# A change to a kernel

A Trainium2 kernel in Tile. Each change is traced through the code before it is run; then its result is given, and at the end why.

## The inputs

From the reference program:

~~~python
D_MODEL = 1024
BATCH = 1
SEQ = 512
DEPTH = 2
N_MIXERS = 2
N_HEADS = 16
HEAD_DIM = 64
ATTN_WIDTH = N_HEADS * HEAD_DIM
A_KV_HEADS = 2
A_WINDOW = 128
B_KV_HEADS = 2
CMP_BLOCK = 32
CMP_STRIDE = 16
CMP_HIDDEN = 256
SEL_BLOCK = 64
SEL_TOPK = 16
SEL_LOCAL = 2
B_WINDOW = 512
REL_BUCKETS = 32
REL_MAX_DIST = 1024
D_FF = -(-(8 * D_MODEL) // (3 * 256)) * 256
BLOCK_Q = 128
SEL_QCHUNK = 64
RMS_EPS = 1e-6
NEG_INF = -1e30
FORCE_SCORE = 1e6
N_A_LAYERS = (DEPTH + 1) // 2
N_B_LAYERS = DEPTH // 2
A_QKV_WIDTH = ATTN_WIDTH + 2 * A_KV_HEADS * HEAD_DIM
B_IN_WIDTH = ATTN_WIDTH + 6 * B_KV_HEADS * HEAD_DIM + 3 * N_HEADS
kernel_name = 'hybrid_swa_sink_nsa_trunk'
_drawn_inputs = setup_inputs
def setup_inputs(seed: int = 0) -> dict:
    key = jax.random.key(seed)
    ks = jax.random.split(key, 18)
    f32 = jnp.float32
    def nrm(k, shape, scale):
        return jax.random.normal(k, shape, f32) * scale
    res_scale = (2 * DEPTH) ** -0.5
    return {
        'x': nrm(ks[0], (BATCH, SEQ, D_MODEL), 1.0),
        'rel_table': nrm(ks[1], (REL_BUCKETS, N_HEADS), 0.5),
        'attn_norm': 1.0 + nrm(ks[2], (DEPTH, D_MODEL), 0.05),
        'ffn_norm': 1.0 + nrm(ks[3], (DEPTH, D_MODEL), 0.05),
        'final_norm': 1.0 + nrm(ks[4], (D_MODEL,), 0.05),
        'a_w_qkv': nrm(ks[5], (N_A_LAYERS, D_MODEL, A_QKV_WIDTH), D_MODEL ** -0.5),
        'a_b_qkv': nrm(ks[6], (N_A_LAYERS, A_QKV_WIDTH), 0.02),
        'a_sinks': nrm(ks[7], (N_A_LAYERS, N_HEADS), 1.0),
        'a_w_o': nrm(ks[8], (N_A_LAYERS, ATTN_WIDTH, D_MODEL), ATTN_WIDTH ** -0.5 * res_scale),
        'a_b_o': nrm(ks[9], (N_A_LAYERS, D_MODEL), 0.02),
        'b_w_in': nrm(ks[10], (N_B_LAYERS, D_MODEL, B_IN_WIDTH), D_MODEL ** -0.5),
        'b_cmp_pos': nrm(ks[11], (N_B_LAYERS, 2, CMP_BLOCK, HEAD_DIM), 0.1),
        'b_cmp_w1': nrm(ks[12], (N_B_LAYERS, 2, CMP_BLOCK * HEAD_DIM, CMP_HIDDEN), (CMP_BLOCK * HEAD_DIM) ** -0.5),
        'b_cmp_w2': nrm(ks[13], (N_B_LAYERS, 2, CMP_HIDDEN, HEAD_DIM), CMP_HIDDEN ** -0.5),
        'b_w_o': nrm(ks[14], (N_B_LAYERS, ATTN_WIDTH, D_MODEL), ATTN_WIDTH ** -0.5 * res_scale),
        'ffn_w_gu': nrm(ks[15], (DEPTH, D_MODEL, 2 * D_FF), D_MODEL ** -0.5),
        'ffn_w_down': nrm(ks[16], (DEPTH, D_FF, D_MODEL), D_FF ** -0.5 * res_scale),
    }
def setup_inputs(seed=0):
    import zlib
    import numpy as np
    out = dict(_drawn_inputs(seed))
    spreads = {}
    factors = {'attn_norm': 4.902, 'a_b_qkv': 5.56, 'a_sinks': 8.0, 'b_cmp_pos': 4.373}
    for name, (base, spread) in spreads.items():
        noise = np.random.default_rng([zlib.crc32(name.encode()), seed]).standard_normal(out[name].shape)
        drawn = base * np.exp(spread * noise) if base else spread * noise
        out[name] = jnp.asarray(drawn.astype(out[name].dtype))
    for name, factor in factors.items():
        out[name] = (out[name] * factor).astype(out[name].dtype)
    return out
~~~

## The kernel

This version passes the check below. Parts that the changes do not touch are left out, as marked.

~~~python
import heapq
import numpy as np
import concourse.bass as bass
import concourse.tile as tile
from concourse import mybir
from concourse._compat import with_exitstack
F32 = mybir.dt.float32
F32R = mybir.dt.float32r
AF = mybir.ActivationFunctionType
ALU = mybir.AluOpType
AX = mybir.AxisListType
PSUM = bass.MemoryType.PSUM
P = 128
T = 512
D = 1024
KT = D // P
H = 16
DH = 64
DFF = 2816
NF = DFF // P
NQ = T // P
NPLAIN = 4
GP = 3
TH = T // 2
NEG = -1e30
BIG = 3.0e38
EPS = 1e-6
NCMP = 31
BUCKET_STARTS = [*range(17), 21, 27, 35, 46, 59, 77, 99, 128, 166, 216, 280, 363, 470]
NB = 32
RVB = 640
RVA = 384
NOP = 39
NT = 6
NPT = 2
NW = 3
NWL = 4
NRAW = 3
NBIAS = 3
BANKS = {"mm": 1, "S": 3, "PT": 2, "O": 2}
OFFS = 60
OFFA = 150
OFFB = 450
OFFL = 50
PLACE = 300
ROUNDS = 6
SPEEDS = ((337.0, 1480.0), (310.0, 1650.0), (285.0, 1850.0))
PLANS = (((285.0, 1850.0), 1.04), ((270.0, 2000.0), 1.02), ((300.0, 1700.0), 1.03))
TRIALS, NOISE = 6, 0.05
ENGINES = ("sp", "pe", "act", "dve", "pool")
UNEVEN = ("sp", "pe", "act", "pool", "dve")
IDLE, WINDOW = 2000.0, 5000.0
SLOT, TABLE_LOAD = 150.0, 1280.0
WOK = 6
def f32(ap):
    return ap.bitcast(F32)
class Steps:
    def __init__(self, **kw):
        self.__dict__.update(kw)
class Op:
    __slots__ = ("eng", "call", "cost", "preds", "after", "index", "span", "succs", "prio", "tiles", "table", "bytes", "port", "late", "first")
class Transfers:
    def __init__(self):
        self.coming, self.queues, self.now = [], {e: [] for e in ENGINES}, 0.0
    def add(self, at, op, alone):
        heapq.heappush(self.coming, (at, op.index, op, alone))
    def until(self, now, events):
        ended = []
        while True:
            active = [q for q in self.queues.values() if q]
            end = self.now + min(q[0][0] for q in active) * len(active) if active else float("inf")
            if self.coming and self.coming[0][0] <= min(end, now):
                at, _, op, alone = heapq.heappop(self.coming)
                self.pass_to(max(at, self.now), active)
                self.queues[op.eng].append([alone, op])
            elif active and end <= now:
                self.pass_to(end, active)
                ended += [(q.pop(0)[1], end) for q in active if q[0][0] <= 1e-6]
# ... lines 79 to 84 left out
    def pass_to(self, time, active):
        for q in active:
            q[0][0] -= (time - self.now) / len(active)
        self.now = time
class Rules:
    def __init__(self):
        self.busy = {e: 0.0 for e in ENGINES}
        self.port = {"dve": (0.0, 0), "pool": (0.0, 0)}
        self.uneven, self.issued, self.gaps = False, False, [(-WINDOW, 0.0)]
    def follows(self, now):
        return (self.uneven or self.issued) and now - self.busy["pool"] < 300.0
    def engines(self, now):
        return UNEVEN if self.follows(now) else ENGINES
    def held(self, op, now):
        if op.eng == "dve" and op.port:
            until, kind = self.port["pool"]
            return until if op.port >= kind else 0.0
        if op.eng == "pool":
            until, kind = self.port["dve"]
            return until if kind >= op.port else 0.0
        return 0.0
    def cost(self, op, now, noise):
        cost = op.cost * (noise if op.eng != "pe" else 1.0)
        if op.eng == "pool":
            self.uneven, self.issued = self.follows(now), op.bytes > 0
            self.port["pool"] = now + (880.0 if op.bytes else cost), op.port
        elif op.eng == "dve" and op.port:
            self.port["dve"] = now + cost, op.port
        elif op.eng == "pe":
            since = self.busy["pe"]
            if now > since + 20.0:
                self.gaps.append((since, now))
            while self.gaps and self.gaps[0][1] < now - WINDOW:
                self.gaps.pop(0)
            if sum(b - max(a, now - WINDOW) for a, b in self.gaps) > IDLE:
                cost *= 2.0
        return cost
class Scheduler:
    LATENCY = {"pe": dict(dve=197.0, act=197.0), "act": dict(dve=135.0, pe=260.0, pool=210.0, act=142.0),
               "dve": dict(act=130.0, pe=256.0, pool=203.0, dve=127.0),
               "pool": dict(pe=135.0, act=75.0, dve=100.0, pool=96.0), "sp": {}}
    TABLE = {"Exp": 1, "Tanh": 1, "Sqrt": 2, "Silu": 3}
    def __init__(self):
        self.ops, self.tiles, self.tags, self.seen, self.offset, self.first = [], {}, {}, {}, 0, False
    def tile(self, pool, shape, dtype, tag, name, bufs):
        t = pool.tile(list(shape), dtype, tag=tag, name=name, bufs=bufs)
        n = t.tensor.name
        self.tiles[n] = tag
        self.tags[tag] = bufs
        return t
    def engine(self, name, eng):
        return Steps(**{m: self.method(name, eng, m) for m in (
            "matmul transpose activation copy tensor_tensor tensor_sub tensor_scalar scalar_tensor_tensor tensor_reduce "
            "tensor_tensor_reduce tensor_copy reciprocal memset dma_start").split() if hasattr(eng, m)})
    @staticmethod
    def region(ap):
        n, dims = ap.tensor.name, [tuple(d) for d in ap.ap]
        space = str(ap.space)
        if bass.MemoryType.PSUM in space:
            return n, (0, 1, 0, 1)
        if bass.MemoryType.DRAM in space:
            lo = ap.offset + sum((c - 1) * st for st, c in dims if st < 0)
            return n, (0, 1, lo, lo + sum((c - 1) * abs(st) for st, c in dims) + 1)
        pitch = int(np.prod(list(ap.tensor.shape)[1:]))
        p0, f0 = divmod(ap.offset, pitch)
        lo = f0 + sum((c - 1) * st for st, c in dims[1:] if st < 0)
        return n, (p0, p0 + dims[0][1], lo, lo + sum((c - 1) * abs(st) for st, c in dims[1:]) + 1)
    def method(self, name, eng, m):
        def record(*args, **kw):
            reads = list(args) + [v for k, v in kw.items() if k not in ("out", "accum_out")]
            writes = [kw["out"] if "out" in kw else reads.pop(0)] + [kw[k] for k in ("accum_out",) if k in kw]
            reads = [x for x in reads if isinstance(x, bass.AP)]
            self.add(name, m, lambda: getattr(eng, m)(*args, **kw), writes, reads, args, kw)
        return record
    def add(self, name, m, call, writes, reads, args, kw):
        op = Op()
        op.eng, op.call, op.preds, op.succs, op.bytes, op.table, op.late = name, call, {}, [], 0, 0, 0.0
        op.prio = len(self.ops) + self.offset
        op.first = self.first
        n = int(np.prod([c for _, c in writes[0].ap][1:]))
        psum = any(bass.MemoryType.PSUM in str(x.space) for x in writes + reads)
        parts = writes[0].ap[0][1]
        rows = sum(int(np.prod([c for _, c in x.ap][1:])) > 1 and bass.MemoryType.PSUM not in str(x.space) for x in reads)
        if name == "pool":
            op.port = 1 if rows else 2
        else:
            op.port = 0 if name != "dve" else 1 if rows > 1 else 2 if (
                rows == 1 and not psum and m in ("tensor_scalar", "tensor_copy")) else 0
        if name == "pe":
            f4 = 1 if m == "transpose" or "float32r" in str(reads[0].dtype) else 4
            op.cost = max(n * f4 * 0.449 + 4.5, 109.0)
        elif m == "dma_start" and name != "pool":
            op.bytes = (7.2 if writes[0].tensor.name.startswith("biasA") else 4) * int(
                np.prod([c for _, c in writes[0].ap])) + 25000
            op.cost, op.late = (475.0, 0.0) if name == "sp" else (330.0, 900.0 if parts == DH or self.first else 3300.0)
        elif name == "act":
            extra = sum(isinstance(kw.get(k), bass.AP) for k in ("bias", "scale", "accum_out"))
            op.cost = n * 0.83 + 93.0 * (1 + extra) - (40.0 if psum else 0.0) + (118.0 if parts == DH else 0.0)
            if m == "activation":
                op.table = self.TABLE.get(args[2].name, 0)
        elif name == "dve":
            if m == "reciprocal":
                op.cost = n * 6.2 + 65.0
            elif m == "tensor_reduce":
                op.cost = int(np.prod([c for _, c in reads[0].ap][1:])) * 1.04 + 130.0
            elif m == "memset" or (m in ("tensor_scalar", "tensor_copy") and not psum):
                op.cost = n * 0.52 + 130.0 + 80.0 * (len(args) > 2 and isinstance(args[2], bass.AP))
            else:
                op.cost = n * 1.04 + 70.0 + (60.0 if m == "scalar_tensor_tensor" else 0.0) + (
                    110.0 if parts < P and n > 100 else 0.0) + (63.0 if isinstance(kw.get("scalar"), bass.AP) else 0.0)
        elif name == "pool":
            if m == "dma_start":
                op.bytes = 6.6 * int(np.prod([c for _, c in writes[0].ap])) + 25000
                op.cost, op.port, op.late = 620.0, 2, 900.0
            elif m == "tensor_tensor":
                op.cost = n * 2.1 + 150.0
            else:
                op.cost = n * 0.83 + 162.0 + 82.0 * sum(isinstance(x, bass.AP) for x in args[2:4])
        op.tiles = {}
        for aps, write in ((writes, True), (reads, False)):
            for ap in aps:
                t, box = self.region(ap)
                past = self.seen.setdefault(t, ([], []))
                for w in (0, 1) if write else (0,):
                    for o, q in past[w]:
                        if o is not op and q[0] < box[1] and box[0] < q[1] and q[2] < box[3] and box[2] < q[3]:
                            op.preds[o] = True
                if t in self.tiles:
                    op.tiles[t] = True
        for aps, w in ((writes, 0), (reads, 1)):
            for ap in aps:
                t, box = self.region(ap)
                self.seen[t][w].append((op, box))
        self.ops.append(op)
    def issue(self):
        ops = self.ops
        for i, op in enumerate(ops):
            op.index = i
            op.succs = []
        for op in ops:
            for p in op.preds:
                p.succs.append(op)
        for op in ops:
            op.after = [(q.index, self.lag(op, q)) for q in op.succs]
        best = None
        for speed, self.margin in PLANS:
            self.rate, self.latency = speed
            for op in ops:
                op.span = op.cost + (op.bytes / self.rate + self.latency + op.late if op.bytes else 0.0)
            far = {}
            for op in reversed(ops):
                far[op] = op.span + max((far[q] + (0.0 if q.eng == op.eng else 150.0) for q in op.succs), default=0.0)
            prio = [op.prio * PLACE - far[op] for op in ops]
            for _ in range(ROUNDS):
                self.rate, self.latency = speed
                span, order, start, given = self.plan(prio)
                prio = self.latest(start, span, given)
                mean = 0.0
                for trial in range(TRIALS):
                    self.rate, self.latency = SPEEDS[trial % len(SPEEDS)]
                    mean += self.replay(order, given, trial) / TRIALS
                if best is None or mean < best[0]:
                    best = mean, order
        for op in best[1]:
            op.call()
    def lag(self, p, q):
        return self.LATENCY[p.eng].get(q.eng, 0.0 if p.eng == "pe" else 100.0)
    def latest(self, start, span, given):
        ops = self.ops
        free = {e: 0.0 for e in ENGINES}
# ... lines 255 to 258 left out
        before = {i: [p for t in ts for p in using[t]] for i, ts in given.items()}
# ... lines 260 to 263 left out
        at = [0.0] * len(ops)
# ... lines 265 to 297 left out
    def replay(self, order, given, trial):
        ops = self.ops
        noise = np.random.RandomState(trial).rand(len(ops)) * NOISE + 1.0
        using, after, waiting = {}, [list(op.after) for op in ops], [len(op.preds) for op in ops]
        for op in ops:
            for t in op.tiles:
# ... lines 304 to 312 left out
        at, events, finish, table, left = [0.0] * len(ops), [0.0], 0.0, 0, len(ops)
        transfers = Transfers()
        def complete(op, end):
            nonlocal finish
            finish = max(finish, end)
            for k, lag in after[op.index]:
                at[k] = max(at[k], end + lag)
                waiting[k] -= 1
                if not waiting[k]:
                    heapq.heappush(events, at[k])
        while left:
# ... lines 324 to 329 left out
            while again:
                again = False
                for e in rules.engines(now):
# ... lines 333 to 335 left out
                    op = line[-1]
                    if waiting[op.index] or at[op.index] > now:
                        continue
                    other = rules.held(op, now)
# ... lines 340 to 355 left out
        return finish
    def plan(self, prio):
        ops = self.ops
        prio = [p - 1e9 * op.first for p, op in zip(prio, ops)]
# ... lines 360 to 368 left out
        first = {tag: 0 for tag in order}
# ... lines 370 to 374 left out
        events, releases = [0.0], []
        waiting = [len(op.preds) for op in ops]
        at = [0.0] * len(ops)
        start = [0.0] * len(ops)
# ... lines 379 to 381 left out
        table, left, result, transfers = 0, len(ops), [], Transfers()
# ... lines 383 to 386 left out
        def unpark(tag):
            for _ in range(min(2, len(parked[tag]))):
                _, p, i = heapq.heappop(parked[tag])
                heapq.heappush(ready[ops[i].eng], (p, i))
# ... lines 391 to 413 left out
        def complete(op, end):
# ... lines 415 to 421 left out
            for k, lag in op.after:
                at[k] = max(at[k], end + lag)
                waiting[k] -= 1
                if not waiting[k]:
                    heapq.heappush(soon[ops[k].eng], (at[k], prio[k], k))
                    heapq.heappush(events, at[k])
# ... lines 428 to 483 left out
def trunk(ctx, tc, a, out):
    ctx.enter_context(tc.manual_schedule())
    nc = tc.nc
    S = Scheduler()
    pe, dve, act, pool, sp = (S.engine(n, e) for n, e in (
        ("pe", nc.tensor), ("dve", nc.vector), ("act", nc.scalar), ("pool", nc.gpsimd), ("sp", nc.sync)))
    sb = ctx.enter_context(tc.tile_pool(name="sb", bufs=1))
    ps = ctx.enter_context(tc.tile_pool(name="ps", bufs=1, space=PSUM))
    dram = ctx.enter_context(tc.tile_pool(name="dram", bufs=1, space=bass.MemoryType.DRAM))
    def bank(tag, name=None):
        return S.tile(ps, (P, T), F32, tag, name or tag, BANKS[tag])
    def tile_of(tag, bufs, name, shape=(P, T), dtype=F32):
        return S.tile(sb, shape, dtype, tag, name, bufs)
    def operand(name, shape=(P, T), dtype=F32R):
        return tile_of("op", NOP, name, shape, dtype)
    def scratch(name, shape=(P, T)):
        return tile_of("t", NT, name, shape)
    def halves(hi, lo, src, aside):
        if aside:
            pool.tensor_scalar(hi, src, 1.0, 1.0, op0=ALU.mult, op1=ALU.mult)
            pool.tensor_tensor(lo, src, f32(hi), ALU.subtract)
        else:
            act.copy(hi, src)
            dve.tensor_sub(lo, src, f32(hi))
        return hi, lo
    def halves_by_dma(hi, lo, raw, src, aside=False):
        if aside:
            pool.tensor_scalar(lo, raw, -1.0, 1.0, op0=ALU.mult, op1=ALU.mult)
        else:
            act.activation(lo, raw, AF.Copy, scale=-1.0)
        pool.dma_start(lo, src, accum_op=ALU.add)
        if aside:
            pool.tensor_scalar(hi, raw, 1.0, 1.0, op0=ALU.mult, op1=ALU.mult)
        else:
            act.copy(hi, raw)
        return hi, lo
    def parts_of_weights():
        return tile_of("whi", NW, "whi", (P, KT * P), F32R), tile_of("wlo", NWL, "wlo", (P, KT * P), F32R)
    def weights(src, cols=KT * P, aside=False, tag="raw", bufs=NRAW, by_dma=False):
        raw = tile_of(tag, bufs, "raw", (P, KT * P), F32)[:, :cols]
        hi, lo = (t[:, :cols] for t in parts_of_weights())
        sp.dma_start(raw, src)
        if by_dma:
            return halves_by_dma(hi, lo, raw, src, aside)
        return halves(hi, lo, raw, aside)
    def step3(o, w, x, k, first, last, n=P):
        c = slice(k * n, (k + 1) * n)
        pe.matmul(o, w[0][:, c], x[0], start=first, stop=False)
        pe.matmul(o, w[0][:, c], x[1], start=False, stop=False)
        pe.matmul(o, w[1][:, c], x[0], start=False, stop=last)
    def mm3(o, w, x, n=P):
        for k in range(len(x)):
            step3(o, w, x[k], k, k == 0, k == len(x) - 1, n=n)
    def mm3_late(o, w, x, n=P):
        line = [(k, 0, xi) for k in range(len(x)) for xi in range(2)] + [(k, 1, 0) for k in range(len(x))]
        for m, (k, wi, xi) in enumerate(line):
            pe.matmul(o, w[wi][:, k * n:(k + 1) * n], x[k][xi], start=m == 0, stop=m == len(line) - 1)
    def project(src, x, n=P, tag="S", by_dma=False):
        w = weights(src, cols=KT * n, by_dma=by_dma)
        p = bank(tag)
        mm3_late(p[:n], w, x, n)
        return p
# ... lines 546 to 552 left out
    def sqrt_ahead(t):
        junk = tile_of("junk", 2, "junk", (P, 1), F32)
        act.activation(junk, t, AF.Sqrt)
    def squares(k, acc):
        sq = scratch("sq")
        act.activation(sq, h[k], AF.Square)
        if k == 0:
            sqrt_ahead(sq[:, :1])
        if k < 2:
            return acc + [sq]
        new = scratch("acc")
        dve.tensor_tensor(new, acc[0], acc[1], ALU.add)
        return [new, sq]
    def scaled(n, k):
        hi, lo = operand(f"xh{n}_{k}"), operand(f"xl{n}_{k}")
        g = gains[:, n, k:k + 1]
        act.activation(hi, h[k], AF.Copy, scale=g)
        dve.scalar_tensor_tensor(lo, h[k], g, f32(hi), op0=ALU.mult, op1=ALU.subtract)
        return hi, lo
    def rms(accs, spread=True):
# ... lines 573 to 584 left out
        dve.tensor_tensor(v, v, y, ALU.mult)
        if not spread:
            dve.scalar_tensor_tensor(y, v, 1.5, y, op0=ALU.add, op1=ALU.mult)
            return y
# ... lines 589 to 593 left out
    def rms_spread(d, queries=False):
        n = int(d.shape[1])
        p = bank("PT", "prs")
        pe.matmul(p[:, :n], f32(ones), d, start=True, stop=True)
        r = tile_of("rstd", 1, "rstd", (P, T), F32)[:, :n]
        dve.tensor_copy(r, p[:, :n])
        if not queries:
            return r
        r8 = tile_of("rstd8", 1, "rstd8", (P, T), F32)
        act.activation(r8, p, AF.Copy, scale=DH ** -0.5)
        return r, r8
    warm, idle = bank("PT", "warm"), tile_of("t", NT, "idle", (P, T), F32R)
    dve.memset(f32(idle), 1.0)
    for n in range(7):
        pe.matmul(warm, ones, idle, start=True, stop=True)
    sqrt_ahead(eps)
    S.first = True
    act.dma_start(gains, a["gains"])
    S.first = False
    rv = dram.tile([H, RVB + RVA], F32, name="rv")
    def tables():
        tab = tile_of("tab", 1, "tab", (NB + 1, H), F32)
        dve.memset(tab, NEG)
        act.dma_start(tab[:NB], a["rel_table"])
        tabs = [tile_of(t, 1, t, (NB + 1, H), F32R) for t in ("tabh", "tabl")]
        halves(*tabs, tab, False)
        for c in range(2):
# ... lines 621 to 626 left out
            for i in range(2):
                pe.matmul(p[:H], tabs[i], ohr, start=i == 0, stop=i == 1)
            act.copy(row, p[:H])
            sp.dma_start(rv[:, c * T:(c + 1) * T], row)
    tables()
# ... lines 632 to 651 left out
    nsink = tile_of("nsink", 1, "nsink", (P, H), F32)
    sp.dma_start(nsink, bass.AP(tensor=a["a_sinks"].tensor, offset=a["a_sinks"].offset, ap=[[0, P], [1, H]]))
    def toeplitz(dst, h0, n, base, cols):
        sp.dma_start(dst, bass.AP(tensor=rv.tensor, offset=rv.offset + h0 * (RVB + RVA) + base,
                                  ap=[[1, P], [RVB + RVA, n], [1, cols]]))
    def backwards(p, rstd):
        t = scratch("ev")
        dve.tensor_tensor(t[:, ::-1], p, rstd, ALU.mult)
        return t
    def both_halves(hi, lo, src, rows, bias=None):
        own = hi[rows]
        for half in (rows.start // DH, 1 - rows.start // DH):
            o = slice(half * DH, (half + 1) * DH)
            if bias is None:
                act.copy(hi[o], src[rows])
            else:
                act.activation(hi[o], src[rows], AF.Identity, bias=bias[rows])
        for half in (0, 1):
            o = slice(half * DH, (half + 1) * DH)
            if bias is None:
                dve.tensor_sub(lo[o], src[rows], f32(own))
            else:
                dve.scalar_tensor_tensor(lo[o], src[rows], bias[rows], f32(own), op0=ALU.add, op1=ALU.subtract)
    def query_pair(p, rstd, tag, bias=None):
        t = scratch("ev")
        dve.tensor_tensor(t, p, rstd, ALU.mult)
        qs = []
        for par in (0, 1):
            q = operand(f"qs{tag}_{par}")
            r, o = slice(par * DH, (par + 1) * DH), slice((1 - par) * DH, (2 - par) * DH)
            if bias is None:
                act.copy(q[r], t[r])
                (dve if par else pool).tensor_tensor(q[o], t[r], f32(q[r]), ALU.subtract)
            else:
                act.activation(q[r], t[r], AF.Identity, bias=bias[r])
                dve.scalar_tensor_tensor(q[o], t[r], bias[r], f32(q[r]), op0=ALU.add, op1=ALU.subtract)
            qs.append(q)
        return qs
    def values(t, name):
        p = bank("PT", "pv")
        for j in range(NQ):
            pe.transpose(p[:, j * P:(j + 1) * P], t[:, j * P:(j + 1) * P], ident)
        p = p.rearrange("p (j c) -> p j c", j=NQ)
        vs = []
        for g in range(2):
            v = tile_of("V", 4, f"{name}{g}", (P, NQ, P), F32R)
            c = slice(g * DH, (g + 1) * DH)
            act.copy(v[:, :, :DH], p[:, :, c])
            dve.tensor_sub(v[:, :, DH:], p[:, :, c], f32(v[:, :, :DH]))
            vs.append(v)
        return vs
    def value_steps(src, v, o, first, last, stacked=None):
        st = Steps()
        rows = 32 if stacked is not None else P
        def t():
            st.pt = bank("PT")
            for hh in range(4):
                pe.transpose(st.pt[:rows, hh * P:(hh + 1) * P], src(hh), ident)
        def hi():
            if stacked is None:
                st.pair = tile_of("PTP", NPT, "ptp", (P, 2, T), F32R)
                st.h = st.pair[:, 0]
            else:
                st.h = stacked
            act.copy(st.h[:rows], st.pt[:rows])
        def lo():
            if stacked is not None:
                dve.tensor_sub(st.h[32:64], st.pt[:32], f32(st.h[:32]))
            else:
                st.l = st.pair[:, 1]
                dve.tensor_sub(st.l, st.pt, f32(st.h))
        def pv():
            if first:
                o.bank = bank("O")
            if stacked is not None:
                pe.matmul(o.bank, v, st.h, start=False, stop=False)
            else:
                pe.matmul(o.bank, v, st.h, start=first, stop=False)
                pe.matmul(o.bank, v, st.l, start=False, stop=last)
        st.t, st.hi, st.lo, st.pv = t, hi, lo, pv
        return st
    def heads_out(o, dst, i):
        t = scratch("ot", (DH, T))
        act.copy(t, o[DH:])
        ov = o.rearrange("p (k r q) -> p k r q", k=2, r=2)
        tv = t.rearrange("p (k r q) -> p k r q", k=2, r=2)
        for par in (0, 1):
            dve.tensor_tensor(dst[par * DH:(par + 1) * DH, :, i * P:(i + 1) * P], ov[:DH, :, par, :], tv[:, :, par, :],
                              ALU.add)
    def play(unit):
        for st in unit.scores:
# ... lines 743 to 746 left out
        for st in unit.values:
# ... lines 748 to 753 left out
    def split(src, name, aside=False):
        return halves(operand(f"{name}h"), operand(f"{name}l"), src, aside)
    def query_job(src, x, rstd, qs, tag, bias=None):
        w = weights(src, aside=True, by_dma=True)
        p = bank("mm")
        mm3_late(p, w, x)
        qs += query_pair(p, rstd, tag, bias=bias)
    def out_first_half(w, x, n, src, bias=None):
        for k in range(KT):
            h[k] = operand(f"h{n}_{k}", dtype=F32)
            sp.dma_start(h[k], src[k])
        for k in range(KT):
            ws = weights(w[k][:, :WOK * P], cols=WOK * P, aside=True, by_dma=True)
            p = bank("mm")
            mm3_late(p, ws, x[:WOK])
            if bias is None:
                dve.tensor_tensor(h[k], p, h[k], ALU.add)
            else:
                dve.scalar_tensor_tensor(h[k], p, bias[:, k:k + 1], h[k], op0=ALU.add, op1=ALU.add)
# ... lines 773 to 786 left out
    def late_last(n):
        return [f for f in range(n) if f % GP < GP - 1] + [GP - 1, 2 * GP - 1]
# ... lines 789 to 857 left out
        def room():
            if not spare:
                tag, bufs, n = homes.pop(0)
                t = tile_of(tag, bufs, "xform", (P, n, 2, TH), F32R)
                spare.extend(t[:, i] for i in range(n))
            return spare.pop(0)
# ... lines 864 to 873 left out
        def put(name, src):
            hi, lo = room(), room()
            if isinstance(src, list):
                for r in range(2):
                    halves(hi[:, r], lo[:, r], src[r], False)
            else:
                halves(hi, lo, src, False)
            res[name].append((hi, lo))
# ... lines 882 to 907 left out
    def seven(srcs, y, n=KT // 2):
        U = n * P
# ... lines 910 to 919 left out
        def two(p, q):
            w = parts_of_weights()
            res = []
            for i, src in enumerate((p, q)):
                c = slice(i * U, (i + 1) * U)
                halves(w[0][:, c], w[1][:, c], src, False)
                res.append([v[:, c] for v in w])
            return res
# ... lines 928 to 935 left out
        def product(o, w, f, fresh, clear):
            line = [(k, 0, xi) for k in range(n) for xi in range(2)] + [(k, 1, 0) for k in range(n)]
            for m, (k, wi, xi) in enumerate(line):
                pe.matmul(o, w[wi][:, k * P:(k + 1) * P], y[f][k][xi], start=clear and m == 0,
                          stop=m == len(line) - 1, skip_group_check=True)
# ... lines 941 to 967 left out
    def seven_down(srcs, y, k):
        p = seven(srcs, y, GP)
        h0, h1 = h[k], h[k + 1]
        for c in (slice(0, TH), slice(TH, T)):
            dve.tensor_tensor(h0[:, c], next(p), h0[:, c], ALU.add)
        dve.tensor_tensor(h1[:, TH:], next(p), h1[:, TH:], ALU.add)
        z = next(p)
        v = h1.rearrange("p (r t) -> p r t", r=2)
        dve.tensor_tensor(v, z[:, None, :].to_broadcast([P, 2, TH]), v, ALU.add)
        dve.tensor_tensor(h1[:, :TH], next(p), h1[:, :TH], ALU.add)
        dve.tensor_tensor(h0, next(p), h0, ALU.add)
# ... lines 979 to 991 left out
    def ffn(layer, x, accs, n):
        new, sums, rstd, y, hid = [], [], None, None, []
# ... lines 994 to 1010 left out
        def plain_down(k, f0, f1, hid, line):
            ws = weights(down(k, f0, f1), cols=(f1 - f0) * P)
            p = bank(("S", "S", "O")[k % 3])
            for f in line:
                step3(p, ws, hid[f], f, f == line[0], f == line[-1])
            dve.tensor_tensor(h[k], p, h[k], ALU.add)
        for k in range(KT):
            plain_down(k, 0, NPLAIN, hid, range(NPLAIN))
        def gate(f):
            parts = seven_out([w[f, 0], w[f + GP, 0]], y)
            for g in parts:
                act.activation(g, g, AF.Silu)
            return parts
        ahead = gate(NPLAIN)
        for f0 in range(NPLAIN, NF, 2 * GP):
            f1 = f0 + 2 * GP
            hid, yh = [None] * 2 * GP, {f: [] for f in ("b11", "b21", "b22", "t1", "t2", "t3", "t4")}
            for f in range(f0, f0 + GP):
# ... lines 1029 to 1036 left out
                if f < f0 + GP - 1:
                    ahead = gate(f + 1)
                elif f1 < NF:
                    ahead = gate(f1)
            if f1 < NF:
# ... lines 1042 to 1050 left out
    KH = [tile_of("K", 4, f"kha{g}", (P, T), F32R) for g in range(2)]
    KL = [tile_of("K", 4, f"kla{g}", (P, T), F32R) for g in range(2)]
# ... lines 1053 to 1057 left out
    rstd, rstd8 = rms_spread(d, queries=True)
    dve.tensor_scalar(bq8, bq[:, :8], DH ** -0.5, None, op0=ALU.mult)
    dve.tensor_scalar(nsink, nsink, -1.0, None, op0=ALU.mult)
    t = backwards(pk, rstd)
    for g in range(2):
        both_halves(KH[g], KL[g], t, slice(g * DH, (g + 1) * DH), bias=bq[:, 8:9])
    t = backwards(pv, rstd)
    t2 = scratch("ev")
    act.activation(t2, t, AF.Identity, bias=bq[:, 9:10])
    VS = values(t2, "va")
    qs = [[], [], [], []]
    for n in range(2):
        qs[0] += query_pair(project(a["a_w_qkv"][n], x, tag=("S", "O")[n]), rstd8, f"a{n}", bias=bq8[:, n:n + 1])
    oT, nx, bias = {}, [None] * KT, {}
    def unit(gq, i):
        g = gq // 2
        nj = min(2, i + 1)
        nk = nj * P
        per = 4 // nj
        U, o = Steps(), Steps()
        kc = slice(T - (i + 1) * P, T - (i + 1) * P + nk)
        ns = nsink[:, 4 * gq:4 * gq + 4]
        def score(b):
            st = Steps()
            def s():
                if b == 0:
                    U.nm = tile_of("nm", 4, "nm", (P, 4), F32)
                    U.sm = tile_of("sm", 4, "sm", (P, 4), F32)
                    U.pp = []
                st.s = bank("S")
                for r in range(per):
                    q = qs[gq][b * per + r][:, i * P:(i + 1) * P]
                    ob = st.s[:, r * nk:(r + 1) * nk]
                    pe.matmul(ob, q, KH[g][:, kc], start=True, stop=False)
                    pe.matmul(ob, q, KL[g][:, kc], start=False, stop=True)
            def m():
                w = operand("pa", (P, per, nk + 1), F32)
                pool.tensor_copy(w[:, :, nk:], ns[:, b * per:(b + 1) * per, None])
                for r in range(per):
                    hh = b * per + r
                    U.pp.append(w[:, r])
                    dve.tensor_tensor_reduce(out=w[:, r, :nk], in0=st.s[:, r * nk:(r + 1) * nk],
                                             in1=bias[gq][:, hh, :nk], scale=-1.0, scalar=ns[:, hh:hh + 1],
                                             op0=ALU.add, op1=ALU.min, accum_out=U.nm[:, hh:hh + 1])
            def e():
                for hh in range(b * per, (b + 1) * per):
                    act.activation(U.pp[hh], U.pp[hh], AF.Exp, scale=-1.0, bias=U.nm[:, hh:hh + 1],
                                   accum_out=U.sm[:, hh:hh + 1])
            return Steps(s=s, m=m, e=e)
        def norm():
            dve.reciprocal(U.sm, U.sm)
            for hh in range(4):
                pool.tensor_scalar(
                    U.pp[hh][:, :nk], U.pp[hh][:, :nk], U.sm[:, hh:hh + 1], 1.0, op0=ALU.mult, op1=ALU.mult)
        def finish():
            heads_out(o.bank, oT[gq], i)
            if i == NQ - 1:
                for k in range(2):
                    nx[2 * gq + k] = split(oT[gq][:, k], f"oa{gq}_{k}", aside=gq < 3)
        U.scores = [score(b) for b in range(nj)]
        U.norm = norm
        U.values = [value_steps(lambda hh, j=j: U.pp[hh][:, j * P:(j + 1) * P], VS[g][:, NQ - 1 - i + j], o,
                                j == 0, j == nj - 1) for j in range(nj)]
        U.out = finish
        return U
    for gq in range(4):
        S.offset = OFFA
        if gq < 3:
            for n in range(2 * gq + 2, 2 * gq + 4):
                query_job(a["a_w_qkv"][n], x, rstd8, qs[gq + 1], f"a{n}", bias=bq8[:, n:n + 1])
        else:
            out_first_half(a["a_w_o"], nx, 1, a["x"], bias=bo)
        S.offset = 0
        bias[gq] = tile_of("bias", NBIAS, "biasA", (P, 4, 256), F32)
        toeplitz(bias[gq], 4 * gq, 4, RVB, 256)
# ... lines 1133 to 1138 left out
    hd = dram.tile([KT, P, T], F32, name="hd")
    for k in range(KT):
        sp.dma_start(hd[k], h[k])
    KW = 32 + 2 * T
    KP = KW + 32
    KH = [tile_of("K", 4, f"khb{g}", (P, KP), F32R) for g in range(2)]
    KL = [tile_of("K", 4, f"klb{g}", (P, KP), F32R) for g in range(2)]
    VC = [tile_of(f"vc{g}", 1, f"vc{g}", (P, P), F32R) for g in range(2)]
    VS = [None, None]
    pos = tile_of("pos", 1, "pos", (P, 2, 2, 8), F32)
    mask0 = tile_of("mask0", 1, "mask0", (P, 1), F32)
    def compress_split(p, rstd):
        t = scratch("ev")
        view = bass.AP(tensor=t.tensor, offset=t.offset + T - 1, ap=[list(t.ap[0]), [-1, 32], [-32, 8], [-TH, 2]])
        pairs = lambda v: v.rearrange("p (c j r) -> p c j r", j=8, r=2)
        dve.tensor_tensor(view, pairs(p), pairs(rstd), ALU.mult)
        z = operand("z", dtype=F32)
        for g in range(2):
            for par in range(2):
                act.dma_start(z[par * DH:(par + 1) * DH, g * TH:(g + 1) * TH],
                              t[g * DH:(g + 1) * DH, par * TH:(par + 1) * TH])
        return z
# ... lines 1161 to 1171 left out
            xt = tile_of(*((("bias", NBIAS), ("PTP", NPT))[s]), "xc", (P, 8, 2, 64), F32R)
# ... lines 1173 to 1175 left out
    def compress_mm(xc, s):
        p = bank("O", "pc")
        for c in range(4):
            wh, wl = weights(a["b_cmp_w1"][s, c], tag="oT", bufs=4)
            for jj in range(4):
                ws = slice(jj * 256, (jj + 1) * 256)
                xj = xc[c // 2][:, c % 2 * 4 + jj].rearrange("p h c -> p (h c)")
                pe.matmul(p[:, :256], xj, wh[:, ws], start=c == 0 and jj == 0, stop=False)
                pe.matmul(p[:, :256], xj, wl[:, ws], start=False, stop=c == 3 and jj == 3)
        return p
    def gelu(p):
        n = DH
        u, v = scratch("cu", (P, 256))[:n], scratch("cv", (P, 256))[:n]
        act.copy(u, p[DH:DH + n, :256])
        dve.tensor_tensor(u, p[:n, :256], u, ALU.add)
        act.activation(v, u, AF.Square)
        dve.tensor_scalar(v, v, 0.044715, 1.0, op0=ALU.mult, op1=ALU.add)
        dve.tensor_tensor(v, v, u, ALU.mult)
        act.activation(v, v, AF.Tanh, scale=float(np.sqrt(2.0 / np.pi)))
        dve.scalar_tensor_tensor(v, v, 1.0, u, op0=ALU.add, op1=ALU.mult)
        return v
# ... lines 1197 to 1201 left out
        hh, hl = operand("chh", (P, 2, n)), operand("chl", (P, 2, n))
        pv = p[:, :2 * n].rearrange("p (k c) -> p k c", k=2)
        act.activation(hh, pv, AF.Copy, scale=0.5)
        dve.scalar_tensor_tensor(hl, pv, 0.5, f32(hh), op0=ALU.mult, op1=ALU.subtract)
# ... lines 1206 to 1225 left out
    def keys(p, c):
        t = backwards(p, rstd)
        for g in range(2):
            both_halves(KH[g][:, c], KL[g][:, c], t, slice(g * DH, (g + 1) * DH))
    kv = lambda n, tag="S": project(a["b_w_in"][n], x, tag=tag)
    qs = [[], [], [], []]
# ... lines 1232 to 1292 left out
    PC = tile_of("u2", 1, "pch", (P, T), F32R)
# ... lines 1294 to 1298 left out
    oT, nx, bias, outs = {}, [None] * KT, {}, {}
    def unit(gq, i, b):
        g = gq // 2
        nk = (i + 1) * P
        ncm = 8 * i + 7
        per = (4, 2, 1, 1)[i]
        U = Steps()
        o = outs.setdefault((gq, i), Steps())
        pc = pcs[gq % 2][i][:, :, NCMP - ncm:NCMP]
        kc = slice(T - nk, T) if b == 0 else slice(KW - nk, KW)
        def mm(ob, hh, c):
            q = qs[gq][hh][:, i * P:(i + 1) * P]
            pe.matmul(ob, q, KH[g][:, c], start=True, stop=False)
            pe.matmul(ob, q, KL[g][:, c], start=False, stop=True)
        def score(n):
            st = Steps()
            heads = range(n * per, (n + 1) * per)
            def s():
                if n == 0:
                    U.nm = tile_of("nmb", 4, "nmb", (P, 8), F32)
                    U.sm = tile_of("smb", 4, "smb", (P, 8), F32)
                    U.pp, U.cs = [], []
                    if b == 0 and i == 3:
                        c = bank("S")
                        for hh in range(4):
                            mm(c[:, hh * 32:(hh + 1) * 32], hh, slice(T, T + 32))
                            U.cs.append(c[:, hh * 32:(hh + 1) * 32])
                st.s = {}
                if i == 0:
                    if b == 1:
                        o.both = []
                        for hh in heads:
                            ob = bank("S")[:, :2 * (P + 32)].rearrange("p (b c) -> p b c", b=2)
                            kv = lambda K: bass.AP(tensor=K.tensor, offset=K.offset + T - P,
                                                   ap=[list(K.ap[0]), [T + 32, 2], [1, P + 32]])
                            q = qs[gq][hh][:, :P]
                            pe.matmul(ob, q, kv(KH[g]), start=True, stop=False)
                            pe.matmul(ob, q, kv(KL[g]), start=False, stop=True)
                            o.both.append(ob)
                    for hh in heads:
                        st.s[hh] = o.both[hh][:, b, :P]
                        if b == 0:
                            U.cs.append(o.both[hh][:, 0, P:])
                    return
                wide = nk + 32 if b == 0 and i < 3 else nk
                fit = T // wide
                for r, hh in enumerate(heads):
                    if r % fit == 0:
                        s_ = bank("S")
                    ob = s_[:, r % fit * wide:(r % fit + 1) * wide]
                    mm(ob, hh, slice(kc.start, kc.start + wide))
                    st.s[hh] = ob[:, :nk]
                    if wide > nk:
                        U.cs.append(ob[:, nk:])
            def low(w, sc, bi, col):
                dve.tensor_tensor_reduce(out=w, in0=sc, in1=bi, scale=-1.0, scalar=BIG, op0=ALU.add, op1=ALU.min,
                                         accum_out=U.nm[:, col:col + 1])
            def m():
                w = operand("pb", (P, per, nk), F32)
                for r, hh in enumerate(heads):
                    U.pp.append(w[:, r])
                    low(w[:, r], st.s[hh], bias[gq][hh][:, :nk], hh)
                    if b == 0:
                        low(pc[:, hh], U.cs[hh][:, NCMP - ncm:NCMP], bias[gq][hh][:, 0:16 * (ncm - 1) + 1:16],
                            4 + hh)
                if b == 0 and n == 4 // per - 1:
                    pool.tensor_tensor(pc, U.nm[:, 4:8, None].to_broadcast([P, 4, ncm]), pc, ALU.subtract)
            def e():
                for hh in heads:
                    act.activation(U.pp[hh], U.pp[hh], AF.Exp, scale=-1.0, bias=U.nm[:, hh:hh + 1],
                                   accum_out=U.sm[:, hh:hh + 1])
                if b == 0 and n == len(U.scores) - 1:
                    act.activation(pc, pc, AF.Exp)
            return Steps(s=s, m=m, e=e)
# ... lines 1373 to 1385 left out
        def finish():
            heads_out(o.bank, oT[gq], i)
            if i == NQ - 1:
                for k in range(2):
                    nx[2 * gq + k] = split(oT[gq][:, k], f"ob{gq}_{k}", aside=gq < 3)
        U.scores = [score(n) for n in range(4 // per)]
        U.norm = norm
        U.values = [value_steps(lambda hh, j=j: U.pp[hh][:, j * P:(j + 1) * P], VS[b][g][:, NQ - 1 - i + j], o,
                                b == 1 and j == 0, b == 0 and j == i) for j in range(i + 1)]
# ... lines 1395 to 1397 left out
        U.out = finish if b == 0 else None
        return U
    for gq in range(4):
        S.offset = OFFB
# ... lines 1402 to 1406 left out
        S.offset = 0
        bias[gq] = []
        for k in range(2):
            bt = tile_of("bias", NBIAS, "bias", (P, 2, T), F32)
# ... lines 1411 to 1420 left out
def tiles_of(w, kt):
    k, n = w.shape
    return np.ascontiguousarray(w.reshape(kt, P, n // P, P).transpose(2, 1, 0, 3)).reshape(n // P, P, kt * P)
def onehot():
    bucket = np.zeros(T, np.int64)
    for b, s in enumerate(BUCKET_STARTS):
        bucket[s:] = b
    oh = np.zeros((NB + 1, RVB + RVA), np.float32)
    for c in range(RVB + RVA):
        u, window = (c, T) if c < RVB else (c - RVB, P)
        dist = u - (P - 1)
        oh[bucket[dist] if 0 <= dist < window else NB, c] = 1.0
    return oh
# ... lines 1434 to 1467 left out
OUTPUTS = {"first": (KT, P, T // 2), "second": (T // 2, D)}
def arrange_back(first, second):
    return np.concatenate([first.reshape(D, T // 2).T, second], axis=0)[None]
def kernel(**inputs):
    import concourse.bacc as bacc
    from concourse.bass_utils import run_bass_kernel_spmd
    arrays = {f"in_{k}": v for k, v in arrange(inputs).items()}
    nc = bacc.Bacc("TRN2", target_bir_lowering=False, num_devices=1)
    aps = {k[3:]: nc.dram_tensor(k, v.shape, mybir.dt.from_np(v.dtype), kind="ExternalInput").ap()
           for k, v in arrays.items()}
    outs = [nc.dram_tensor(f"out_{n}", s, F32, kind="ExternalOutput").ap() for n, s in OUTPUTS.items()]
    with tile.TileContext(nc) as tc:
        trunk(tc, aps, outs)
    r = run_bass_kernel_spmd(nc, [arrays], core_ids=[0])
    return arrange_back(*(np.asarray(r.results[0][f"out_{n}"]) for n in OUTPUTS))
~~~

## The check

Each version is built for the chip and then run in the instruction-level simulator with its race detector on. The run must end, and the outputs must be finite and agree with the reference within bounds. A version can fail by a data race, a semaphore race, a deadlock, NaN or inf, wrong values, a read of memory that it has not written, or a refusal by the build. The simulator fills memory that was never written with NaN and refuses most reads of bytes that still belong to an earlier tile. Tile gives a tile its slot at its first write; tiles of one tag take their slots in the order in which the code first writes them, while other ready work may be reordered; a deadlock over slots is found when the kernel is built.

## Change 1, to the kernel above

~~~diff
--- before.py
+++ after.py
@@ -46,6 +46,7 @@
 ROUNDS = 6
 SPEEDS = ((337.0, 1480.0), (310.0, 1650.0), (285.0, 1850.0))
 PLANS = (((285.0, 1850.0), 1.04), ((270.0, 2000.0), 1.02), ((300.0, 1700.0), 1.03))
+SWITCH = 150.0
 TRIALS, NOISE = 6, 0.05
 ENGINES = ("sp", "pe", "act", "dve", "pool")
 UNEVEN = ("sp", "pe", "act", "pool", "dve")
@@ -58,7 +59,7 @@
     def __init__(self, **kw):
         self.__dict__.update(kw)
 class Op:
-    __slots__ = ("eng", "call", "cost", "preds", "after", "index", "span", "succs", "prio", "tiles", "table", "bytes", "port", "late", "first")
+    __slots__ = ("eng", "call", "cost", "preds", "after", "index", "span", "succs", "prio", "tiles", "table", "bytes", "port", "late", "first", "more")
 class Transfers:
     def __init__(self):
         self.coming, self.queues, self.now = [], {e: [] for e in ENGINES}, 0.0
@@ -125,7 +126,7 @@
                "pool": dict(pe=135.0, act=75.0, dve=100.0, pool=96.0), "sp": {}}
     TABLE = {"Exp": 1, "Tanh": 1, "Sqrt": 2, "Silu": 3}
     def __init__(self):
-        self.ops, self.tiles, self.tags, self.seen, self.offset, self.first = [], {}, {}, {}, 0, False
+        self.ops, self.tiles, self.tags, self.seen, self.offset, self.first, self.pair = [], {}, {}, {}, 0, False, None
     def tile(self, pool, shape, dtype, tag, name, bufs):
         t = pool.tile(list(shape), dtype, tag=tag, name=name, bufs=bufs)
         n = t.tensor.name
@@ -173,6 +174,8 @@
         if name == "pe":
             f4 = 1 if m == "transpose" or "float32r" in str(reads[0].dtype) else 4
             op.cost = max(n * f4 * 0.449 + 4.5, 109.0)
+            if self.pair is not None:
+                op.cost *= 0.5
         elif m == "dma_start" and name != "pool":
             op.bytes = (7.2 if writes[0].tensor.name.startswith("biasA") else 4) * int(
                 np.prod([c for _, c in writes[0].ap])) + 25000
@@ -201,6 +204,15 @@
             else:
                 op.cost = n * 0.83 + 162.0 + 82.0 * sum(isinstance(x, bass.AP) for x in args[2:4])
         op.tiles = {}
+        joined = bool(self.pair)
+        if joined:
+            self.pair[0].more.append(call)
+            self.pair[0].cost += op.cost
+            op = self.pair[0]
+        elif self.pair is not None:
+            op.more, op.cost = [call], op.cost + SWITCH
+            op.call = lambda: [c() for c in op.more]
+            self.pair.append(op)
         for aps, write in ((writes, True), (reads, False)):
             for ap in aps:
                 t, box = self.region(ap)
@@ -215,7 +227,8 @@
             for ap in aps:
                 t, box = self.region(ap)
                 self.seen[t][w].append((op, box))
-        self.ops.append(op)
+        if not joined:
+            self.ops.append(op)
     def issue(self):
         ops = self.ops
         for i, op in enumerate(ops):
@@ -604,7 +617,7 @@
         return r, r8
     warm, idle = bank("PT", "warm"), tile_of("t", NT, "idle", (P, T), F32R)
     dve.memset(f32(idle), 1.0)
-    for n in range(7):
+    for n in range(13):
         pe.matmul(warm, ones, idle, start=True, stop=True)
     sqrt_ahead(eps)
     S.first = True
@@ -676,15 +689,16 @@
         t = scratch("ev")
         dve.tensor_tensor(t, p, rstd, ALU.mult)
         qs = []
+        if bias is not None:
+            hi, lo = operand(f"qh{tag}"), operand(f"ql{tag}")
+            act.activation(hi, t, AF.Identity, bias=bias)
+            dve.scalar_tensor_tensor(lo, t, bias, f32(hi), op0=ALU.add, op1=ALU.subtract)
+            return [(hi[r], lo[r]) for r in (slice(0, DH), slice(DH, P))]
         for par in (0, 1):
             q = operand(f"qs{tag}_{par}")
             r, o = slice(par * DH, (par + 1) * DH), slice((1 - par) * DH, (2 - par) * DH)
-            if bias is None:
-                act.copy(q[r], t[r])
-                (dve if par else pool).tensor_tensor(q[o], t[r], f32(q[r]), ALU.subtract)
-            else:
-                act.activation(q[r], t[r], AF.Identity, bias=bias[r])
-                dve.scalar_tensor_tensor(q[o], t[r], bias[r], f32(q[r]), op0=ALU.add, op1=ALU.subtract)
+            act.copy(q[r], t[r])
+            (dve if par else pool).tensor_tensor(q[o], t[r], f32(q[r]), ALU.subtract)
             qs.append(q)
         return qs
     def values(t, name):
@@ -1073,7 +1087,7 @@
         g = gq // 2
         nj = min(2, i + 1)
         nk = nj * P
-        per = 4 // nj
+        per = 2
         U, o = Steps(), Steps()
         kc = slice(T - (i + 1) * P, T - (i + 1) * P + nk)
         ns = nsink[:, 4 * gq:4 * gq + 4]
@@ -1084,12 +1098,17 @@
                     U.nm = tile_of("nm", 4, "nm", (P, 4), F32)
                     U.sm = tile_of("sm", 4, "sm", (P, 4), F32)
                     U.pp = []
-                st.s = bank("S")
-                for r in range(per):
-                    q = qs[gq][b * per + r][:, i * P:(i + 1) * P]
-                    ob = st.s[:, r * nk:(r + 1) * nk]
-                    pe.matmul(ob, q, KH[g][:, kc], start=True, stop=False)
-                    pe.matmul(ob, q, KL[g][:, kc], start=False, stop=True)
+                    U.s = [bank("S") for _ in range(2)]
+                    S.pair = []
+                    for heads in ((0, 3), (2, 1)):
+                        for step in range(3):
+                            for hh in heads:
+                                r = slice(hh % 2 * DH, (hh % 2 + 1) * DH)
+                                q = qs[gq][hh][step == 2][:, i * P:(i + 1) * P]
+                                pe.matmul(U.s[hh // 2][:, hh % 2 * nk:(hh % 2 + 1) * nk], q,
+                                          (KL if step == 1 else KH)[g][r, kc], start=step == 0, stop=step == 2)
+                    S.pair = None
+                st.s = U.s[b]
             def m():
                 w = operand("pa", (P, per, nk + 1), F32)
                 pool.tensor_copy(w[:, :, nk:], ns[:, b * per:(b + 1) * per, None])
@@ -1114,7 +1133,7 @@
             if i == NQ - 1:
                 for k in range(2):
                     nx[2 * gq + k] = split(oT[gq][:, k], f"oa{gq}_{k}", aside=gq < 3)
-        U.scores = [score(b) for b in range(nj)]
+        U.scores = [score(b) for b in range(2)]
         U.norm = norm
         U.values = [value_steps(lambda hh, j=j: U.pp[hh][:, j * P:(j + 1) * P], VS[g][:, NQ - 1 - i + j], o,
                                 j == 0, j == nj - 1) for j in range(nj)]
~~~

### Trace

1. The hunks, in order.
- `SWITCH`, slot `more`, `self.pair`: cost-model fields only.
- `add`: halves the PE cost inside a pair, and joins all calls recorded while `S.pair` is a list into one op.
- Warm-up: 13 matmuls instead of 7 into bank `warm` (tag PT).
- `query_pair`, biased case: full-height `hi`, `lo` (tag op, [128, 512] F32R), returned as 64-partition slices. The unbiased path is unchanged.
- Layer A `unit`: `per = 2`. At b == 0 two S banks are taken and 12 matmuls with K = 64 are issued. `range(2)` scores always run.

2. The join in `add`. The first call sees `self.pair == []`, so `joined` is False. The `elif` sets `op.more = [call]` and appends op to `pair`; `if not joined` then appends it to `self.ops`. Calls 2 to 12 see a non-empty list and rebind `op = self.pair[0]`.
- Does the lambda run the right list? It closes over the `op` of the first invocation, which that invocation never rebinds. It therefore runs all 12 calls in recorded order.
- Do the joined calls lose dependencies? The region loop runs on the rebound op, so `preds`, `tiles` and `seen` collect all twelve. `o is not op` blocks a self-edge.
- Only PE calls lie between `S.pair = []` and `S.pair = None`, so the single `op.eng` is right.

3. Warm-up. Each matmul has `start=True, stop=True` on the same full bank and reads `idle`, which `dve.memset(f32(idle), 1.0)` wrote. Six more repeats add no reader and no new bytes.

4. `query_pair`. `act.activation(hi, t, AF.Identity, bias=bias)` writes all 128 partitions of `hi`. Then `lo = t + bias - hi` is written on all 128.
- `bias` is `bq8[:, n:n + 1]`, a [128, 1] pointer, written earlier by `dve.tensor_scalar(bq8, ...)`.
- `t`, `bias` and `hi` all start at partition 0, so the quadrant rule for two SBUF inputs is met.
- Two op tiles per call are taken, as before.
- `qs[gq]` gets four (hi, lo) entries. Head hh sits on partitions `hh % 2 * 64` onward, matching the old `par`.
- Layer B calls without bias and keeps plain tiles for `mm`.

5. Arithmetic of one head. `qs[gq][hh][step == 2]` indexes the tuple with a bool: steps 0 and 1 use hi, step 2 uses lo. The K side is KH, KL, KH. The sum is qh·kh + qh·kl + ql·kh, which drops only ql·kl, the term `step3` also omits. That term is the product of two rounding residues.
- Are rows `r` of K written? `both_halves` writes `hi[o]` and `lo[o]` for both halves, so partitions 64 to 127 hold the same keys as 0 to 63.
- For odd heads q and K both start at partition 64, row tile (64, 0). For even heads both start at 0, row tile (0, 0). The start partitions agree.

6. Bank layout, from `U.s[hh // 2][:, hh % 2 * nk:(hh % 2 + 1) * nk]`.
- For i ≥ 1, nk = 256: head 0 uses bank A columns 0:256, head 1 A 256:512, head 2 bank B 0:256, head 3 B 256:512.
- For i = 0, nk = 128: the columns are 0:128 and 128:256.
- `m` reads `st.s[:, r * nk:(r + 1) * nk]` with `st.s = U.s[b]` and `hh = b * 2 + r`, exactly these regions. `U.pp` fills in order 0 to 3.
- For i = 0 `pa` becomes two tiles [128, 2, 129] in place of one [128, 4, 129]. That is one extra op slot, and the i ≥ 1 units already take two.

7. Issue sequence in one unit (bank, row tile):
- 1: h0 start (A, 0). 2: h3 start (B, 64). 3: h0 (A, 0). 4: h3 (B, 64). 5: h0 stop (A, 0). 6: h3 stop (B, 64).
- 7: h2 start (B, 0). 8: h1 start (A, 64). 9: h2. 10: h1. 11: h2 stop. 12: h1 stop.

Do the written-bits survive? The Trainium skill, "PSUM — Partial Sum Buffer", states that a starting matmul clears the bits of its whole bank but leaves the data. It also states that matmuls start and complete in program order. Matmul 7 clears B after h3's group ended at 6, and matmul 8 clears A after h0's ended at 5. No bank holds two open groups, and finished sums stay readable.

8. Do two row tiles write one bank together? Bank A is written by row tile 0 (h0), then by row tile 64 (h1). Bank B is written by row tile 64 (h3), then by row tile 0 (h2). All outputs span 128 partitions, so they share every quadrant.
- The same page states that different row tiles may not access one bank at the same time, that software must synchronise them, and that such writes raise the collision error or give wrong sums.
- Matmul 6 (B, row tile 64) is directly followed by matmul 7 (B, row tile 0).
- The Trainium skill, "TensorE: Matmul & The Clock Gate", states that matmuls on distinct row groups run concurrently, starting about 4 ns apart. Program order of start and end does not keep them from overlapping.
- Matmul 7 shares its row tile with 5, so it can begin once 5 is done, while 6 is still streaming 256 columns (128 at i = 0) into B.
- What separates 6 from 7? The columns are disjoint (B 256:512 and B 0:256), so there is no data dependency. Tile gives two TensorE instructions queue order only, and its stated exception is exactly this case: two row tiles writing one bank, here through the one tile `U.s[1]`. The joined op emits the twelve calls with nothing between them.
- Matmuls 5 and 8 on bank A have two matmuls between them, but no wait either.
- Before the change every score matmul used all 128 rows, so this conflict is new. It occurs in every unit, first at gq = 0.

9. Slots. `BANKS["S"]` is 3, and a unit now claims two banks in one op. For i ≥ 1 a unit needed two before. Both are released by `m` reads that need only op, nm, bias and nsink tiles. A following unit waits for two free banks, which those reads provide. `plan`, `play` and `may_take` are partly left out, so the order they choose is not traced.

10. Weighing. The scheduler join, the query split, the indices and the written-bits all close on printed lines. The slot question shows no cycle in what is printed. The remaining fault is step 8: writes from row tiles 64 and 0 into bank `U.s[1]` at the turn from heads (0, 3) to (2, 1), with only queue order between them. It is present on every schedule, because the twelve matmuls are emitted as one block. The forecast is a PSUM bank conflict reported as a data race in the first attention unit of layer A.

Verdict before the run: it fails with a data race (chance of passing: 30 in 100).

### Result

The version failed with a data race.

~~~text
PsumBankConflict: PSUM bank conflict (core 0): PE WRITE(S_184) and the earlier PE WRITE(S_184) both use PSUM bank 4, partitions 0-31, and nothing orders them: the earlier instruction is PE instruction #141 and engine PE is only synchronized with PE instructions through #122. PSUM collision: two Tensor Engine matmuls from different row tiles (stationary operands at SBUF partitions 64 and 0, tiling mode 64x128) write the same PSUM bank quadrant (partitions 0-127 and 0-127) without ordering. The PE array runs different row tiles of one tiling mode concurrently; on trn2 this is NRT error 1004 (PSUM_COLLISION) at 4 or more fp32 columns per matmul and silently wrong sums at 1-2 columns.
Prior Instruction I-3011 :  PE Matmult wait:S[DVE_49]>=47 out=[dt.float32@S_184_set+128:[[512, 128], [1, 128]]] in=[dt.float32r@kha0_133_set+33152:[[512, 64], [1, 128]], dt.float32r@qla1_164_set+32768:[[512, 64], [1, 128]]] start_tensor_calc=False stop_tensor_calc=True tile_size=(64, 128) tile_position=(64, 0) 
Current Instruction I-3012 :  PE Matmult out=[dt.float32@S_184_set:[[512, 128], [1, 128]]] in=[dt.float32r@kha0_133_set+384:[[512, 64], [1, 128]], dt.float32r@qha1_163_set:[[512, 64], [1, 128]]] start_tensor_calc=True stop_tensor_calc=False tile_size=(64, 128) tile_position=(0, 0) 
~~~

## Trying a fix

Step 8 found this. `S_184` is `U.s[1]` at i = 0: I-3011 ends head 3 from partition 64 at column 128, I-3012 starts head 2 from partition 0 at column 0. A repair must give each bank one row tile, with each score reading its own bank.

~~~diff
--- before.py
+++ after.py
@@ -1098,13 +1098,13 @@
                     U.nm = tile_of("nm", 4, "nm", (P, 4), F32)
                     U.sm = tile_of("sm", 4, "sm", (P, 4), F32)
-                    U.pp = []
+                    U.pp = [None] * 4
                     U.s = [bank("S") for _ in range(2)]
                     S.pair = []
-                    for heads in ((0, 3), (2, 1)):
+                    for heads in ((0, 1), (2, 3)):
                         for step in range(3):
                             for hh in heads:
                                 r = slice(hh % 2 * DH, (hh % 2 + 1) * DH)
                                 q = qs[gq][hh][step == 2][:, i * P:(i + 1) * P]
-                                pe.matmul(U.s[hh // 2][:, hh % 2 * nk:(hh % 2 + 1) * nk], q,
+                                pe.matmul(U.s[hh % 2][:, hh // 2 * nk:(hh // 2 + 1) * nk], q,
                                           (KL if step == 1 else KH)[g][r, kc], start=step == 0, stop=step == 2)
                     S.pair = None
@@ -1112,13 +1112,13 @@
             def m():
                 w = operand("pa", (P, per, nk + 1), F32)
-                pool.tensor_copy(w[:, :, nk:], ns[:, b * per:(b + 1) * per, None])
+                pool.tensor_copy(w[:, :, nk:], ns[:, b:b + 3:2, None])
                 for r in range(per):
-                    hh = b * per + r
-                    U.pp.append(w[:, r])
+                    hh = b + 2 * r
+                    U.pp[hh] = w[:, r]
                     dve.tensor_tensor_reduce(out=w[:, r, :nk], in0=st.s[:, r * nk:(r + 1) * nk],
                                              in1=bias[gq][:, hh, :nk], scale=-1.0, scalar=ns[:, hh:hh + 1],
                                              op0=ALU.add, op1=ALU.min, accum_out=U.nm[:, hh:hh + 1])
             def e():
-                for hh in range(b * per, (b + 1) * per):
+                for hh in (b, b + 2):
                     act.activation(U.pp[hh], U.pp[hh], AF.Exp, scale=-1.0, bias=U.nm[:, hh:hh + 1],
                                    accum_out=U.sm[:, hh:hh + 1])
~~~

Heads 0 and 2 now fill one bank from row tile 0, heads 1 and 3 the other from row tile 64, and each group closes before the next starts in its bank. A bank that changes row tile between units passes through the reads in `m` first. The risks are the head order in `m` and `e`, the strided sink slice, and slot order in the left-out planner. The indices close on printed lines, so a pass is likely. Chance of passing: 80 in 100.

The patched version passed the check.

The pass confirms that one row tile per bank removes the reported conflict, and that the head order in `m` and `e`, the strided sink slice and the slot order hold; the patched version was not run on a chip. The patch cures the fault. It keeps the paired row tiles and the release of one bank per score, and adds no wait. No hunk was tested alone. The "must" before the patch is too strict: a wait between the two row tiles' writes to a bank would also order them.

## Why change 1 failed

The rule stands in the message and in the Trainium skill, "PSUM — Partial Sum Buffer", which agree: different row tiles of one tiling mode may not write one bank quadrant together, even at disjoint columns, and software must order them. The kernel before the change also packed several heads per bank, but every score matmul there used all 128 rows.

The fault is not only the simulator's: that page reports error 1004 at 4 or more fp32 columns, and these matmuls write 128 (not run on a chip).

The trace in hindsight. The forecast was right, and step 8 decided it with its matmuls 6 and 7. The code contradicts step 1's "cost-model fields only": `more` holds the calls that are issued and `self.pair` joins them into one block, as step 2 says.

Step 10's "first attention unit of layer A" fits the operands and the 128 columns, that is gq = 0 and i = 0, though the order of units rests on left-out lines. Step 9 left `plan`, `play` and `may_take` untraced, since they are not fully printed; the failing version was built, so it had no slot deadlock, and the patched version passed with its own layout. The second pair in step 8, matmuls 5 and 8 on `U.s[0]`, is not in the message, so the run does not settle it; the patched version lacks it.

To carry over. When a change splits matmuls into row tiles of the PE array, list the PSUM bank and row tile of every matmul in issue order. Two row tiles of one tiling mode writing one bank quadrant need a wait or an explicit drain between them, since queue order and disjoint columns do not separate them.
